# A change to a kernel

A Trainium2 kernel in raw Bass. Each change is traced through the code before it is run; then its result is given, and at the end why.

## The inputs

From the reference program:

~~~python
D_MODEL = 1024
BATCH = 1
SEQ = 1024
DEPTH = 1
N_MEM = 256
HEAD_DIM = 64
MIX_WIDTH = D_MODEL
NSA_HEADS = (MIX_WIDTH // 2) // HEAD_DIM
NSA_KV_GROUPS = 2
NSA_HPG = NSA_HEADS // NSA_KV_GROUPS
NSA_WIDTH = NSA_HEADS * HEAD_DIM
NSA_KV_WIDTH = NSA_KV_GROUPS * HEAD_DIM
CMP_BLOCK = 32
CMP_STRIDE = 16
CMP_HIDDEN = 2 * HEAD_DIM
SEL_BLOCK = 64
SEL_TOPK = 8
WINDOW = 512
Q_BLOCK = 128
RET_HEADS = (MIX_WIDTH - NSA_WIDTH) // HEAD_DIM
RET_WIDTH = RET_HEADS * HEAD_DIM
RET_CHUNK = 128
ROPE_BASE = 10000.0
PROJ_WIDTH = NSA_WIDTH + 6 * NSA_KV_WIDTH + 3 * NSA_HEADS + 4 * RET_WIDTH
PROJ_SPLIT_POINTS = (NSA_WIDTH, NSA_WIDTH + 6 * NSA_KV_WIDTH,
                     NSA_WIDTH + 6 * NSA_KV_WIDTH + 3 * NSA_HEADS)
MEM_HEADS = 4
MEM_WIDTH = MEM_HEADS * HEAD_DIM
N_GROUPS = 4
EXPERTS_PER_GROUP = 8
N_EXPERTS = N_GROUPS * EXPERTS_PER_GROUP
TOP_K_IN_GROUP = 2
EXPERT_FF = D_MODEL // 4
MOE_BLOCK = 128
EPS = 1e-6
NEG_INF = -1e30
FORCE_SCORE = 1e9
~~~

The reference program's inputs, by name, type and shape:

~~~text
x: float32 [1, 1024, 1024]
mem: float32 [1, 256, 1024]
mix_norm: float32 [1, 1024]
w_in: float32 [1, 1024, 3352]
nsa_q_norm: float32 [1, 64]
nsa_kcmp_norm: float32 [1, 64]
nsa_ksel_norm: float32 [1, 64]
nsa_kwin_norm: float32 [1, 64]
cmp_pos_k: float32 [1, 32, 64]
cmp_pos_v: float32 [1, 32, 64]
cmp_k_w1: float32 [1, 2048, 128]
cmp_k_w2: float32 [1, 128, 64]
cmp_v_w1: float32 [1, 2048, 128]
cmp_v_w2: float32 [1, 128, 64]
nsa_out_norm: float32 [1, 512]
ret_out_norm: float32 [1, 512]
w_out: float32 [1, 1024, 1024]
mem_x_norm: float32 [1, 1024]
mem_kv_norm: float32 [1, 1024]
mem_wq: float32 [1, 1024, 256]
mem_wkv: float32 [1, 1024, 512]
mem_q_norm: float32 [1, 64]
mem_k_norm: float32 [1, 64]
mem_wo: float32 [1, 256, 1024]
ffn_norm: float32 [1, 1024]
router_group_w: float32 [1, 1024, 4]
router_group_b: float32 [1, 4]
router_expert_w: float32 [1, 4, 1024, 8]
router_expert_b: float32 [1, 4, 8]
exp_w_gate: float32 [1, 32, 1024, 256]
exp_w_up: float32 [1, 32, 1024, 256]
exp_w_down: float32 [1, 32, 256, 1024]
~~~

## The kernel

This version passes the check below. Parts that the changes do not touch are left out, as marked.

~~~python
from contextlib import ExitStack
import numpy as np
import concourse.bass as bass
from concourse import mybir
F32 = mybir.dt.float32
F32R = mybir.dt.float32r
BF16 = mybir.dt.bfloat16
I32 = mybir.dt.int32
ALU = mybir.AluOpType
ACT = mybir.ActivationFunctionType
AX = mybir.AxisListType
P = 128
D = 1024
S = 1024
KT = D // P
NT = S // P
HD = 64
NH = 8
NG = 2
HPG = NH // NG
PROJ = 3352
NMEM = 256
MH = 4
NC = 64
NCR = 63
CB = 32
CS = 16
NSEL = 16
NE = 32
# ... lines 30 to 64 left out
def bc(ap, shape):
    return ap.to_broadcast(shape)
def heads(ap, n=NH):
    return ap.rearrange("p (h d) -> p h d", h=n)
def phase_project(nc, m, io):
    with ExitStack() as st:
        sem = phase_semaphores(nc, m)
        sb = lambda n, s, d=F32: st.enter_context(nc.sbuf_tensor(n, s, d))
        ps = lambda n: st.enter_context(nc.psum_tensor(n, [P, 512], F32))
# ... lines 74 to 113 left out
        with nc.Block() as block:
# ... lines 115 to 159 left out
            def _(act):
                def load_x(i):
                    if i:
                        act.wait_ge(s["sq"], i)
                    act.dma_start(x[:], xv[i]).then_inc(s["x_in"], 16)
                def square(i):
                    act.wait_ge(s["x_in"], 16 * i + 16)
                    nc.scalar.activation(junk[:], x[:], ACT.Square, accum_out=ssx[:]).then_inc(s["sq"], 1)
                def evac(i, c):
# ... lines 169 to 171 left out
                    nc.scalar.activation(raw[:, c, 0:n], src[:, 0:n], ACT.Copy, scale=xr[:]).then_inc(s["raw"], 1)
                def keep_q(i):
                    act.wait_ge(s["turned"], 5 * i + 3)
                    if i:
                        act.wait_ge(s["qout"], 16 * i)
                    nc.scalar.activation(qT[:], tp[0][:], ACT.Copy, scale=m.qgain[:]).then_inc(s["evac"], 1)
                    act.wait_ge(s["turned"], 5 * i + 4)
# ... lines 179 to 182 left out
                def keep_k(i):
                    act.wait_ge(s["turned"], 5 * i + 5)
                    nc.scalar.activation(kt[:, 1], tp[0][:, 0:256].rearrange("p (a q) -> p a q", a=2), ACT.Copy,
                                         scale=m.gcol[:, 2:3]).then_inc(s["evac"], 1)
                def body(i, last):
# ... lines 188 to 199 left out
                    act.wait_ge(s["turned"], 5 * i + 1)
                    nc.scalar.activation(rqT[:], tp[1][:].rearrange("p (k q) -> p k q", k=4),
                                         ACT.Copy).then_inc(s["evac"], 1)
                    evac(i, Q)
                    act.wait_ge(s["turned"], 5 * i + 2)
                    nc.scalar.activation(rkT[:], tp[0][:].rearrange("p (k q) -> p k q", k=4),
                                         ACT.Copy).then_inc(s["evac"], 1)
# ... lines 207 to 223 left out
            def _(pool):
# ... lines 225 to 241 left out
                def body(i, last):
# ... lines 243 to 249 left out
                    pool.wait_ge(s["ms"], i + 1)
                    nc.gpsimd.tensor_tensor(pw[:], stat[:], m.mhalf[:, 0:12], ALU.pow).then_inc(s["rs"], 1)
# ... lines 252 to 262 left out
            def _(dve):
# ... lines 264 to 274 left out
                def mean_x(i):
                    dve.wait_ge(s["sq"], i + 1)
                    nc.vector.tensor_scalar(xms[:], ssx[:], 1.0 / D, EPS, ALU.mult, ALU.add).then_inc(s["xms"], 1)
                def body(i, last):
# ... lines 279 to 301 left out
                    nc.vector.tensor_scalar(stat[:], stat[:], 1.0 / HD, EPS, ALU.mult, ALU.add).then_inc(s["ms"], 1)
                    dve.wait_ge(s["rs"], i + 1)
                    nc.vector.tensor_tensor(heads(qn[:]), heads(raw[:, Q, :]),
                                            bc(pw[:, 0:8].unsqueeze(2), [P, NH, HD]), ALU.mult).then_inc(s["qn"], 1)
# ... lines 306 to 347 left out
            def _(pe):
                def turn(bank, pieces):
                    for k, p in enumerate(pieces):
                        last = nc.tensor.transpose(tp[bank][:, k * P:(k + 1) * P], p, m.c("ident"))
                    last.then_inc(s["turned"], 1)
# ... lines 353 to 419 left out
def phase_keys(nc, m, io):
    T = 2
    with ExitStack() as st:
        sem = phase_semaphores(nc, m)
        sb = lambda n, s, d=F32: st.enter_context(nc.sbuf_tensor(n, s, d))
        ps = lambda n: st.enter_context(nc.psum_tensor(n, [P, 512], F32))
# ... lines 426 to 450 left out
        with nc.Block() as block:
# ... lines 452 to 461 left out
            def _(act):
# ... lines 463 to 475 left out
                for n in range(4):
                    act.wait_ge(s["turned"], n + 1)
                    t, h = divmod(n, 2)
                    nc.scalar.activation(hT[:, 4 * h:4 * h + 4, t * P:(t + 1) * P],
                                         tp[n % 2][:].rearrange("p (k q) -> p k q", k=4), ACT.Copy
                                                 ).then_inc(s["evac"], 1)
                for t in range(T):
                    act.wait_ge(s["projected"], t + 1)
                    nc.scalar.activation(kv[:, t], pj[t][:], ACT.Copy).then_inc(s["kraw"], 1)
                gates(1)
                act.wait_ge(s["cleared"], 1)
                for t in range(T):
                    act.wait_ge(s["turned"], 4 + t + 1)
                    for half in range(2):
                        r = slice(HD * half, HD * half + HD)
                        nc.scalar.activation(m.kmT[r, :, half, t * P:(t + 1) * P],
                                             tp[t % 2][r, 0:256].rearrange("p (k q) -> p k q", k=2), ACT.Copy,
                                             scale=m.gcol[r, 4:5])
                act.wait_ge(s["cturned"], 1)
                for half in range(2):
                    r = slice(HD * half, HD * half + HD)
                    nc.scalar.activation(m.kcT[r, :, half, 0:NCR],
                                         ctp[r, 0:2 * NCR].rearrange("p (g c) -> p g c", g=NG),
                                         ACT.Copy, scale=m.gcol[r, 5:6])
            @block.gpsimd
            def _(pool):
# ... lines 502 to 508 left out
                pool.wait_ge(s["ms"], 1)
                nc.gpsimd.tensor_tensor(pw[0:NCR], stat[0:NCR], m.mhalf[0:NCR, 0:2], ALU.pow).then_inc(s["rs"], 1)
            @block.vector
            def _(dve):
# ... lines 513 to 533 left out
                done(nc.vector.memset(m.kcT[:], 0.0))
# ... lines 535 to 541 left out
                for t in range(T):
                    nc.vector.scalar_tensor_tensor(mem[:, t], mem[:, t], mpw[:, t:t + 1], gmem[:], ALU.mult,
                                                   ALU.mult).then_inc(s["normed"], 1)
# ... lines 545 to 547 left out
                done(nc.vector.tensor_copy(m.identb[:], m.c("ident")))
# ... lines 549 to 567 left out
                nc.vector.tensor_scalar(stat[0:NCR], stat[0:NCR], 1.0 / HD, EPS, ALU.mult, ALU.add).then_inc(s["ms"], 1)
# ... lines 569 to 571 left out
                dve.wait_ge(s["rs"], 1)
                for dup in range(2):
                    nc.vector.tensor_tensor(kn[0:NCR, :, dup, :], kc[0:NCR],
                                            bc(pw[0:NCR].unsqueeze(2), [NCR, NG, HD]), ALU.mult).then_inc(s["kn"], 1)
            @block.tensor
            def _(pe):
# ... lines 578 to 587 left out
                for n in range(4):
                    t, h = divmod(n, 2)
                    pe.wait_ge(s["normed"], t + 1)
                    if n >= 2:
                        pe.wait_ge(s["evac"], n - 1)
                    for k in range(4):
                        last = nc.tensor.transpose(tp[n % 2][:, k * P:(k + 1) * P],
                                                   mem[:, t, (4 * h + k) * P:(4 * h + k + 1) * P], m.c("ident"))
                    last.then_inc(s["turned"], 1)
# ... lines 597 to 605 left out
                for t in range(T):
                    for k in range(2):
                        last = nc.tensor.transpose(tp[t][:, k * P:(k + 1) * P], mkn[:, t, k * P:(k + 1) * P],
                                                   m.c("ident"))
                    last.then_inc(s["turned"], 1)
# ... lines 611 to 618 left out
                for g in range(NG):
                    last = nc.tensor.transpose(ctp[:, g * NCR:(g + 1) * NCR],
                                               kn[0:NCR, g].rearrange("p a d -> p (a d)"), m.c("ident")[0:NCR, 0:NCR])
# ... lines 622 to 628 left out
def phase_select(nc, m, io):
    with ExitStack() as st:
        sem = phase_semaphores(nc, m)
        sb = lambda n, s, d=F32: st.enter_context(nc.sbuf_tensor(n, s, d))
        ps = lambda n: st.enter_context(nc.psum_tensor(n, [P, 512], F32))
        qT = sb("sq", [P, NT, 512])
# ... lines 635 to 638 left out
        top = sb("stop", [P, NG, 8])
# ... lines 640 to 644 left out
        s = {n: sem("s_" + n) for n in (
            "scored nmax expd probs turned evac outed taken imped impt notsel nturned nevac chain cleared kept rows_in").split()}
# ... lines 647 to 649 left out
        with nc.Block() as block:
            @block.sync
            def _(sp):
                for i in range(NT):
                    sp.dma_start(qT[:, i, :], m.q_d[i]).then_inc(qs[i], 16)
                sp.dma_start(m.tail[:, 0:2 * S + 2], io["chosen"]).then_inc(s["rows_in"], 16)
# ... lines 656 to 658 left out
                for i in range(NT):
                    sp.wait_ge(s["taken"], i + 1)
                    if i:
                        sp.wait_ge(s["kept"], 16 * i)
                    sp.dma_start(m.oc_d[i * P:(i + 1) * P, 0:512], ocmp[i % 2][:]).then_inc(s["kept"], 16)
                sp.wait_ge(s["kept"], 16 * NT)
            @block.gpsimd
            def _(pool):
                pool.wait_ge(s["rows_in"], 16)
                nc.gpsimd.tensor_copy(m.chosen[:].rearrange("p g k -> p (g k)"), m.tail[:, 0:2 * S])
                nc.gpsimd.tensor_copy(m.plain[:], bc(m.tail[:, 2 * S:2 * S + 2].unsqueeze(2), [P, NG, P]))
            @block.tensor
            def _(pe):
                def scores(i):
                    pe.wait_ge(qs[i], 16)
                    if i >= 2:
                        pe.wait_ge(s["expd"], i - 1)
                    for a in range(4):
                        at = slice(a * P, (a + 1) * P)
                        nc.tensor.matmul(sp_[i % 2][:, at], qT[:, i, at], m.kcT[:, a // 2].rearrange("p a c -> p (a c)"),
                                         start=True, stop=False)
                        last = nc.tensor.matmul(sp_[i % 2][:, at], m.identb[:],
                                                bc(m.cbiasb[:, i * NC:(i + 1) * NC].unsqueeze(1), [P, 2, NC]),
                                                start=False, stop=True)
                    last.then_inc(s["scored"], 1)
                def outputs(i):
# ... lines 685 to 687 left out
                    for k in range(4):
                        last = nc.tensor.transpose(tp[i % 2][:, k * P:(k + 1) * P], sc[i % 2][:, k * P:(k + 1) * P],
                                                   m.c("ident"))
                    last.then_inc(s["turned"], 1)
# ... lines 692 to 706 left out
                def unchosen(n):
# ... lines 708 to 710 left out
                    for g in range(NG):
                        last = nc.tensor.transpose(nt[0:NSEL, g * P:(g + 1) * P], m.notsel[:, n, g, :], m.c("ident"))
# ... lines 713 to 723 left out
            def _(act):
                def exponentials(i):
                    act.wait_ge(s["nmax"], i + 1)
                    if i >= 2:
                        act.wait_ge(s["turned"], i - 1)
# ... lines 729 to 733 left out
                    last.then_inc(s["expd"], 1)
                def unchosen(n):
                    act.wait_ge(s["nturned"], n + 1)
                    nc.scalar.activation(m.notselT[0:NSEL, n], nt[0:NSEL, 0:NG * P].rearrange("p (g q) -> p g q", g=NG),
                                         ACT.Copy).then_inc(s["nevac"], 1)
                act.wait_ge(s["cleared"], 1)
                exponentials(0)
                for i in range(NT):
                    if i + 1 < NT:
                        exponentials(i + 1)
                    act.wait_ge(s["turned"], i + 1)
                    if i >= 2:
                        act.wait_ge(s["outed"], i - 1)
                    nc.scalar.activation(pT[i % 2][:], tp[i % 2][:].rearrange("p (k q) -> p k q", k=4),
                                         ACT.Copy).then_inc(s["evac"], 1)
                    act.wait_ge(s["outed"], i + 1)
                    if i >= 2:
                        act.wait_ge(s["kept"], 16 * (i - 1))
                    nc.scalar.activation(ocmp[i % 2][:], oc[i % 2][:], ACT.Copy).then_inc(s["taken"], 1)
# ... lines 753 to 756 left out
            def _(dve):
                done = Chain(dve, s["chain"])
                def maximum(i):
                    dve.wait_ge(s["scored"], i + 1)
                    nc.vector.tensor_reduce(mx[i % 2][:], heads(sp_[i % 2][:]), AX.X, ALU.max,
                                            negate=True).then_inc(s["nmax"], 1)
                def finish(i):
                    dve.wait_ge(s["expd"], i + 1)
                    b, d = heads(sc[i % 2][:]), den[i % 2]
                    if i == 0:
                        done(nc.vector.tensor_tensor(b, b, bc(m.c("cmask")[:, 0:NC].unsqueeze(1), [P, NH, NC]), ALU.mult))
                        done(nc.vector.tensor_reduce(d[:], b, AX.X, ALU.add))
                        done(nc.vector.tensor_scalar(d[:], d[:], 1e-30, None, ALU.max))
                    done(nc.vector.reciprocal(d[:], d[:]))
                    nc.vector.tensor_tensor(b, b, bc(d[:].unsqueeze(2), [P, NH, NC]), ALU.mult).then_inc(s["probs"], 1)
                def choose(i):
                    n = i - first_sel
                    dve.wait_ge(s["imped"], n + 1)
                    a = m.c("impa")[:, i * NSEL:(i + 1) * NSEL].unsqueeze(1)
                    b = m.c("impb")[:, i * NSEL:(i + 1) * NSEL].unsqueeze(1)
# ... lines 777 to 780 left out
                    for g in range(NG):
                        done(nc.vector.max(top[:, g, :], imp[:, g, :]))
                    for g in range(NG):
                        done(nc.vector.match_replace(m.notsel[:, n, g, :], top[:, g, :], imp[:, g, :], TAKEN))
# ... lines 785 to 788 left out
                for i in range(NT):
                    if i + 1 < NT:
                        maximum(i + 1)
                    finish(i)
# ... lines 793 to 795 left out
def attention_slots():
    for i in range(NT):
        for branch, k0, n in ((0, 0, i + 1), (1, max(0, i - 4), min(i + 1, 5))):
            for b in range(n):
                for g in range(NG):
                    yield i, branch, k0, b, n, g
def maximum_pieces(i):
    for h in range(NH):
        for branch, k0, n in ((0, 0, i + 1), (1, max(0, i - 4), min(i + 1, 5))):
            for c in range(0, n, 4):
                yield h, branch, k0, c, min(4, n - c), n
def phase_attend(nc, m, io):
    slots = list(attention_slots())
    pieces = [list(maximum_pieces(i)) for i in range(NT)]
    before = list(m.taken)
    U, J = len(slots), len(slots) // 2
    first_slot = [next(n for n, u in enumerate(slots) if u[0] == i) for i in range(NT)] + [U]
    turn_of, rotation = [], [0]
    for p in pieces:
        turn_of.append(rotation[-1] + len(p))
        rotation.append(turn_of[-1] + 1)
    last_pair, added = {}, [0]
    for n, (i, branch, k0, b, nb, g) in enumerate(slots):
# ... lines 819 to 825 stand in the diff
        i = slots[n][0]
        k, total = n - first_slot[i], first_slot[i + 1] - first_slot[i]
        if i + 1 == NT:
            return range(0), False
        use, count = max(1, total - 2), len(pieces[i + 1])
        return range(count * min(k, use) // use, count * min(k + 1, use) // use), k == total - 1
    def steps_at(j):
        for i in range(NT):
            room = min(STEPS, i + 2)
            for k in range(1, STEPS + 1):
                if last_pair[2 * i + 1] + GATE + -(-k * room // STEPS) == j:
                    yield i, k
    with ExitStack() as st:
        sem = phase_semaphores(nc, m)
        sb = lambda n, s, d=F32: st.enter_context(nc.sbuf_tensor(n, s, d))
        ps = lambda n: st.enter_context(nc.psum_tensor(n, [P, 512], F32))
        qlo = [sb(f"aqlo{b}", [P, NH, P], F32R) for b in range(3)]
        qhi = [sb(f"aqhi{b}", [P, NH, P], F32R) for b in range(3)]
        ocmp = [sb(f"aoc{b}", [P, 512]) for b in range(2)]
        acc = [[sb(f"aacc{branch}{g}", [P, 512]) for g in range(NG)] for branch in range(2)]
        pT = [m.kcvcT[:, b // 2, 512 * (b % 2):512 * (b % 2) + 512] for b in range(4)]
        pT += [m.middle[:, 1024 + 512 * b:1536 + 512 * b] for b in range(2)]
        NB = len(pT)
        oT = [m.middle[:, 512 * b:512 * b + 512] for b in range(2)]
        t1, t2, out = [m.tail[:, k * 512:(k + 1) * 512] for k in range(3)]
# ... lines 851 to 864 stand in the diff
        nc.clear_and_free_semaphores(before)
        ocv = m.oc_d.rearrange("(t p) d -> t p d", p=P)
        def target(n):
            i, branch, k0, b, nb, g = slots[n]
            return acc[branch][g][:] if b == 0 else pT[added[n] % NB]
        with nc.Block() as block:
            @block.sync
            def _(sp):
                def load_q(i):
                    if i >= 3:
                        sp.wait_ge(s["scored"], first_slot[i - 2])
                    q = qlo[i % 3][:].bitcast(F32).rearrange("p (a b) q -> p a b q", b=2)
                    for parity in range(2):
                        for half in range(2):
# ... lines 879 to 904 left out
            def _(pe):
                def marks_of(i, branch, k0, c, n, total):
                    masks = []
                    if branch and i >= 4 and c == 0:
# ... lines 909 to 912 left out
                def maximum(i, p):
                    h, branch, k0, c, n, total = pieces[i][p]
                    f = rotation[i] + p
                    if p == 0:
                        pe.wait_ge(s["hi"], i + 1)
                    if f >= 2:
                        pe.wait_ge(s["read"], f - 1)
                    g = h // HPG
                    kT = m.kwT if branch else m.ksT
                    dst = mx[f % 2]
                    masks = marks_of(i, branch, k0, c, n, total)
                    chosen = not branch and i >= m.first_sel
# ... lines 925 to 932 left out
                    last.then_inc(s["top"], 1)
                def turn_shift(i):
                    f = turn_of[i]
                    pe.wait_ge(s["wide"], i + 1)
                    pe.wait_ge(s["read"], f - 1)
                    nc.tensor.transpose(mx[f % 2][:, 0:P], m.tail[:, 2048:2048 + P],
                                        m.c("ident")).then_inc(s["top"], 1)
                def scores(n):
                    i, branch, k0, b, nb, g = slots[n]
                    first = n == first_slot[i]
                    if first:
                        pe.wait_ge(s["lo"], i + 1)
                    if n >= 2:
                        pe.wait_ge(s["expd"], n - 1)
                    keys = (m.kwT if branch else m.ksT)[:, g, (k0 + b) * P:(k0 + b + 1) * P]
                    dst = sT[n % 2]
                    for j, q in enumerate((qhi, qlo)):
                        nc.tensor.matmul(dst[:], keys, q[i % 3][:, 4 * g:4 * g + 4, :].rearrange("p h q -> p (h q)"),
                                         start=j == 0, stop=False)
                    for at, mask in marks_of(i, branch, k0, b, 1, nb):
                        nc.tensor.matmul(dst[:], mask[:], bc(m.identb[:].unsqueeze(1), [P, 4, P]), start=False, stop=False)
                    if first:
                        pe.wait_ge(s["read"], turn_of[i] + 1)
                    keep = m.plain[:, g, :] if branch else m.chosen[:, g, b * P:(b + 1) * P]
                    nc.tensor.matmul(dst[:], keep, shift[i % 2],
                                     start=False, stop=True).then_inc(s["scored"], 1)
                def values(j):
                    i, branch, k0, b, nb, _ = slots[2 * j]
# ... lines 961 to 967 stand in the diff
                                                start=b == 0, stop=b == nb - 1)
                    last.then_inc(s["valued"], 1)
# ... lines 970 to 983 stand in the diff
                pe.wait_ge(s["ready"], 2)
                for p in range(len(pieces[0])):
                    maximum(0, p)
                turn_shift(0)
                for j in range(J + BACK):
                    if j < J:
                        for n in (2 * j, 2 * j + 1):
                            scores(n)
                            some, turning = share(n)
                            for p in some:
                                maximum(slots[n][0] + 1, p)
                            if turning:
                                turn_shift(slots[n][0] + 1)
                    if 1 <= j <= J:
                        values(j - 1)
                    for x in at_pair(j, DEN):
                        denominators(x)
                    for x in at_pair(j, BACK):
                        turn_back(x)
            @block.scalar
            def _(act):
                def high(i):
                    act.wait_ge(q_in[i % 3], 64 * (i // 3 + 1))
                    nc.scalar.activation(qhi[i % 3][:], qlo[i % 3][:].bitcast(F32), ACT.Copy).then_inc(s["hi"], 1)
                def exponentials(n):
                    i, branch, k0, b, nb, g = slots[n]
                    e = added[n]
                    act.wait_ge(s["scored"], n + 1)
                    if b == 0 and i:
                        act.wait_ge(s["denned"], 2 * (i - 1) + branch + 1)
                    if b and e >= NB:
# ... lines 1015 to 1023 stand in the diff
                        high(i + 2)
            @block.gpsimd
            def _(pool):
                def low(i):
                    pool.wait_ge(s["hi"], i + 1)
                    q = qlo[i % 3][:]
                    nc.gpsimd.tensor_tensor(q, q.bitcast(F32), qhi[i % 3][:], ALU.subtract).then_inc(s["lo"], 1)
                def add(n):
                    i, branch, k0, b, nb, g = slots[n]
                    pool.wait_ge(s["expd"], n + 1)
                    if b == 1:
                        pool.wait_ge(s["valued"], n // 2)
                    else:
                        pool.wait_ge(s["summed"], added[n] - 1)
                    a = acc[branch][g][:]
                    nc.gpsimd.tensor_tensor(a, a, target(n), ALU.add).then_inc(s["summed"], 1)
                def root(i):
                    pool.wait_ge(s["ms"], i + 1)
                    nc.gpsimd.tensor_tensor(pw[:], stat[:], m.mhalf[:, 0:8], ALU.pow).then_inc(s["rs"], 1)
                low(0)
                low(1)
                for j in range(J + GATE + STEPS + 1):
                    for n in (2 * j, 2 * j + 1):
                        if n < U:
# ... lines 1048 to 1054 left out
                    for i, k in steps_at(j):
# ... lines 1056 to 1058 left out
            def _(dve):
                done = Chain(dve, s["chain"])
                def maximum(i, p):
                    h, branch, k0, c, n, total = pieces[i][p]
                    f = rotation[i] + p
                    dve.wait_ge(s["top"], f + 1)
                    nc.vector.tensor_reduce(nm[:, 2 * branch + h // HPG, h % HPG, c // 4:c // 4 + 1], mx[f % 2][:, 0:n * P],
                                            AX.X, ALU.max, negate=True).then_inc(s["read"], 1)
                def widen(i):
                    dve.wait_ge(s["read"], turn_of[i])
                    if i >= m.first_sel:
                        done(nc.vector.tensor_copy(wide[:, 0:2, 16:32], m.notsel[:, i - m.first_sel]))
                    done(nc.vector.tensor_reduce(wide[:, 0:2, 0:4], nm[:, 0:2, :, 0:-(-(i + 1) // 4)], AX.X, ALU.min))
                    nc.vector.tensor_reduce(wide[:, 2:4, 0:4], nm[:, 2:4, :, 0:-(-min(i + 1, 5) // 4)], AX.X,
                                            ALU.min).then_inc(s["wide"], 1)
                def spread(i):
                    f = turn_of[i]
# ... lines 1076 to 1095 stand in the diff
                    g3 = m.gate[:, i * 24:(i + 1) * 24].rearrange("p (h c) -> p c h", c=3)
                    if step == 1:
                        dve.wait_ge(s["gated"], 2 * i + 2)
                        done(nc.vector.tensor_tensor(t1, t1, t2, ALU.add))
                    elif step == 2:
                        dve.wait_ge(oc_in[b], 16 * (i // 2 + 1))
                        done(nc.vector.tensor_tensor(heads(t2), heads(ocmp[b][:]),
                                                     bc(g3[:, 0, :].unsqueeze(2), [P, NH, HD]), ALU.mult))
                        done(nc.vector.tensor_tensor(t1, t1, t2, ALU.add))
                    elif step == 3:
                        done(nc.vector.tensor_tensor(t2, t1, t1, ALU.mult))
                    elif step == 4:
                        done(nc.vector.tensor_reduce(stat[:], heads(t2), AX.X, ALU.add))
                        nc.vector.tensor_scalar(stat[:], stat[:], 1.0 / HD, EPS, ALU.mult,
                                                ALU.add).then_inc(s["ms"], 1)
                    elif step == 5:
                        dve.wait_ge(s["rs"], i + 1)
                        done(nc.vector.tensor_tensor(heads(t1), heads(t1), bc(pw[:].unsqueeze(2), [P, NH, HD]),
                                                     ALU.mult))
                    else:
                        if i:
                            dve.wait_ge(s["oout"], 16 * i)
# ... lines 1118 to 1124 stand in the diff
                widen(0)
                spread(0)
                for j in range(J + GATE + STEPS + 1):
                    for n in (2 * j, 2 * j + 1):
                        if n < U:
                            i = slots[n][0] + 1
                            some, turning = share(n)
                            for p in some:
                                maximum(i, p)
                                if p == len(pieces[i]) - 1:
# ... lines 1135 to 1143 stand in the diff
                        gate(x)
AGE = dict(A=0, B=1, C=2, D=3, E=4, F=5)
ORDER = "EFDCBA"
TURNS = dict(A=2, B=2, C=1, D=2, E=1, F=2)
def phase_mix(nc, m, io):
    steps = [[(X, st - AGE[X]) for X in ORDER if 0 <= st - AGE[X] < NT] for st in range(NT + 5)]
    use, f = {}, 0
    for step in steps:
        for X, t in step:
            use[X, t] = f
            f += TURNS[X]
    with ExitStack() as st:
        sem = phase_semaphores(nc, m)
        sb = lambda n, s, d=F32: st.enter_context(nc.sbuf_tensor(n, s, d))
        ps = lambda n, w=512: st.enter_context(nc.psum_tensor(n, [P, w], F32))
        o = [sb(f"xo{b}", [P, D]) for b in range(2)]
        gx, gf = sb("xgx", [P, D]), sb("xgf", [P, D])
# ... lines 1161 to 1172 left out
        qb, ov = ps("xqb"), ps("xov")
        s = {n: sem("x_" + n) for n in (
            "w_in turned evac mmA mmB mmC mmD mmE mmF x1 x2 sqA sqE msA msE msB rsA rsE rsB h1 h3 h3out qraw qn nmax "
            "expd om lg chain late_in").split()}
# ... lines 1177 to 1180 left out
        with nc.Block() as block:
            @block.sync
            def _(sp):
                def load(t):
                    if t >= 2:
                        sp.wait_ge(s["turned"], use["A", t - 2] + 2)
# ... lines 1187 to 1209 left out
            def _(pe):
                def turn(X, t):
                    f = use[X, t]
                    src = dict(A=lambda k: o[t % 2][:, k * P:(k + 1) * P], B=lambda k: h1[:, k * P:(k + 1) * P],
                               C=lambda k: qn[:, k * P:(k + 1) * P],
                               D=lambda k: pr[:].rearrange("p h c -> p (h c)")[:, k * P:(k + 1) * P],
                               E=lambda k: om[:, k * P:(k + 1) * P], F=lambda k: h3[:, k * P:(k + 1) * P])[X]
                    if X == "A":
                        pe.wait_ge(o_in[t % 2], 32 * (t // 2 + 1))
                    else:
                        ready, n = dict(B=(s["h1"], 1), C=(s["qn"], 1), D=(s["expd"], MH), E=(s["om"], 1), F=(s["h3"], 1))[X]
                        pe.wait_ge(ready, n * (t + 1))
                    for j in range(TURNS[X]):
                        if f + j >= 2:
                            pe.wait_ge(s["evac"], f + j - 1)
                        for k in range(4 if TURNS[X] == 2 else 2):
                            last = nc.tensor.transpose(tp[(f + j) % 2][:, k * P:(k + 1) * P], src(4 * j + k),
                                                       m.c("ident"))
                        last.then_inc(s["turned"], 1)
# ... lines 1229 to 1233 left out
                def product(X, t):
# ... lines 1235 to 1258 left out
                    elif X == "C":
                        if t:
                            pe.wait_ge(s["expd"], MH * t)
# ... lines 1262 to 1265 left out
                    elif X == "D":
                        if t:
                            pe.wait_ge(s["om"], t)
                        for h in range(MH):
                            for k in range(2):
                                last = nc.tensor.matmul(ov[:, h * HD:(h + 1) * HD], turned_to[X][:, 2 * h + k, :],
# ... lines 1272 to 1281 left out
            def _(act):
                counts = dict(A=(s["mmA"], 2), B=(s["mmB"], 1), C=(s["mmC"], 1), D=(s["mmD"], 1), E=(s["mmE"], 2), F=(s["mmF"], 1))
                def evac(X, t):
# ... lines 1285 to 1288 left out
                    for j in range(TURNS[X]):
                        act.wait_ge(s["turned"], f + j + 1)
                        k = 4 if TURNS[X] == 2 else 2
                        nc.scalar.activation(turned_to[X][:, 4 * j:4 * j + k, :],
                                             tp[(f + j) % 2][:, 0:k * P].rearrange("p (k q) -> p k q", k=k), ACT.Copy,
                                             scale=m.mqgain[:] if X == "C" else 1.0).then_inc(s["evac"], 1)
                def work(X, t):
# ... lines 1296 to 1301 left out
                    elif X == "B":
                        act.wait_ge(s["mmB"], t + 1)
                        nc.scalar.activation(qraw[:], qb[:, 0:256], ACT.Copy).then_inc(s["qraw"], 1)
                    elif X == "C":
                        act.wait_ge(s["nmax"], t + 1)
                        for h in range(MH):
                            nc.scalar.activation(pr[:, h, :], sc[:, h * NMEM:(h + 1) * NMEM], ACT.Exp,
                                                 bias=nm[:, h:h + 1], accum_out=den[:, h:h + 1]).then_inc(s["expd"], 1)
# ... lines 1310 to 1328 left out
            def _(pool):
                for step in steps:
                    for X, t in step:
                        if X in "ABE":
                            ms, rs, a, b, n = dict(A=(s["msA"], s["rsA"], msA, rsA, 1), B=(s["msB"], s["rsB"], stq, pwq, 4),
                                                   E=(s["msE"], s["rsE"], msE, rsE, 1))[X]
                            pool.wait_ge(ms, t + 1)
                            nc.gpsimd.tensor_tensor(b[:], a[:], m.mhalf[:, 0:n], ALU.pow).then_inc(rs, 1)
            @block.vector
            def _(dve):
# ... lines 1339 to 1350 left out
                def choose(t):
# ... lines 1352 to 1354 left out
                    G, E = m.lg[:, t, 0:4], m.lg[:, t, 4:36].rearrange("p (g e) -> p e g", g=4)
                    hottest(G, m.gmax[:, t:t + 1], 4, key[:, 0:4], m.ghot[:, t, :])
                    done(nc.vector.tensor_tensor(big[:].rearrange("p (g e) -> p e g", g=4), E,
                                                 bc(m.ghot[:, t, :].unsqueeze(1), [P, EG, 4]), ALU.mult))
                    done(nc.vector.tensor_reduce(e8[:], big[:].rearrange("p (g e) -> p e g", g=4), AX.X, ALU.add))
                    hottest(e8[:], m.top[:, 0, t:t + 1], EG, key[:], m.ehot[:, 0, t, :])
                    done(nc.vector.scalar_tensor_tensor(e8[:], m.ehot[:, 0, t, :], TAKEN, e8[:], ALU.mult, ALU.add))
                    hottest(e8[:], m.top[:, 1, t:t + 1], EG, key[:], m.ehot[:, 1, t, :])
                def work(X, t):
                    if X == "A":
# ... lines 1365 to 1370 left out
                        if t:
                            dve.wait_ge(s["turned"], use["B", t - 1] + 2)
                        nc.vector.scalar_tensor_tensor(h1[:], m.x1[:, t, :], rsA[:], gx[:], ALU.mult,
                                                       ALU.mult).then_inc(s["h1"], 1)
                    elif X == "B":
# ... lines 1376 to 1380 left out
                        if t:
                            dve.wait_ge(s["turned"], use["C", t - 1] + 1)
                        nc.vector.tensor_tensor(heads(qn[:], MH), heads(qraw[:], MH),
                                                bc(pwq[:].unsqueeze(2), [P, MH, HD]), ALU.mult).then_inc(s["qn"], 1)
                    elif X == "C":
                        dve.wait_ge(s["mmC"], t + 1)
                        if t:
                            dve.wait_ge(s["expd"], MH * t)
                        nc.vector.tensor_reduce(nm[:], heads(sc[:], MH), AX.X, ALU.max, negate=True
                                ).then_inc(s["nmax"], 1)
                    elif X == "D":
                        dve.wait_ge(s["mmD"], t + 1)
                        if t:
                            dve.wait_ge(s["turned"], use["E", t - 1] + 1)
                        nc.vector.tensor_tensor(heads(om[:], MH), heads(ov[:, 0:256], MH),
                                                bc(rden[:].unsqueeze(2), [P, MH, HD]), ALU.mult).then_inc(s["om"], 1)
                    elif X == "E":
# ... lines 1398 to 1402 left out
                        if t:
                            dve.wait_ge(s["turned"], use["F", t - 1] + 2)
# ... lines 1405 to 1411 left out
                for step in steps:
                    for X, t in step:
                        if X == "D":
                            dve.wait_ge(s["expd"], MH * (t + 1))
                            done(nc.vector.reciprocal(rden[:], den[:]))
# ... lines 1417 to 1424 left out
def phase_route(nc, m, io):
    with ExitStack() as st:
        sem = phase_semaphores(nc, m)
        sb = lambda n, s, d=F32: st.enter_context(nc.sbuf_tensor(n, s, d))
        ps = lambda n, w=512: st.enter_context(nc.psum_tensor(n, [P, w], F32))
        gs, d = m.gexp, m.dexp
        hot = sb("rhot", [P, 2, NT, NE])
        both = sb("rboth", [P, NT, NE])
        runs = sb("rruns", [P, NT + 1, NE])
        posf, prod = sb("rposf", [P, NT, NE]), sb("rprod", [P, 2, NT, NE])
        over, ovend, ovst, ones = [sb("r" + n, [P, NE]) for n in "over ovend ovst one".split()]
        cmp_ = sb("rcmp", [P, NE, 16])
        pos, ov, ex, q, item, row = [sb("rt" + n, [P, 2, NT]) for n in "pos ov ex q item row".split()]
# ... lines 1438 to 1445 left out
        with nc.Block() as block:
# ... lines 1447 to 1453 left out
            def _(pe):
                pe.wait_ge(s["both"], 1)
                rows = both[:].rearrange("p t e -> p (t e)")
                nc.tensor.matmul(pp[:, 0:256], m.c("before"), rows, start=True, stop=True)
                nc.tensor.matmul(tot[:, 0:256], m.c("ones"), rows, start=True, stop=True).then_inc(s["counted"], 1)
# ... lines 1459 to 1465 left out
            def _(dve):
                done = Chain(dve, s["chain"])
                tt, ts, red = nc.vector.tensor_tensor, nc.vector.tensor_scalar, nc.vector.tensor_reduce
                for k in range(2):
                    done(tt(hot[:, k].rearrange("p t (g e) -> p t g e", g=4),
                            bc(m.ghot[:].unsqueeze(3), [P, NT, 4, EG]),
                            bc(m.ehot[:, k].unsqueeze(2), [P, NT, 4, EG]), ALU.mult))
                tt(both[:], hot[:, 0], hot[:, 1], ALU.add).then_inc(s["both"], 1)
                tt(gs[:], m.lg[:, :, 0:4], bc(m.gmax[:].unsqueeze(2), [P, NT, 4]), ALU.subtract).then_inc(s["gs"], 1)
                tt(d[:], m.top[:, 1], m.top[:, 0], ALU.subtract).then_inc(s["d"], 1)
                done(nc.vector.memset(runs[:, 0, :], 0.0))
                done(nc.vector.memset(ones[:], 1.0))
                done(tt(prod[:], hot[:], bc(m.c("eid").unsqueeze(1).unsqueeze(1), [P, 2, NT, NE]), ALU.mult))
# ... lines 1479 to 1485 left out
                done(tt(cmp_[:, :, 0:7], bc(runs[:, NT, :].unsqueeze(2), [P, NE, 7]),
                        bc(thr.unsqueeze(1), [P, NE, 7]), ALU.is_gt))
                done(red(over[:], cmp_[:, :, 0:7], AX.X, ALU.add))
                done(nc.vector.tensor_tensor_scan(ovend[:], ones[:], over[:], 0.0, ALU.mult, ALU.add))
                done(tt(ovst[:], ovend[:], over[:], ALU.subtract))
                for dst, table in ((pos, bc(posf[:].unsqueeze(1), [P, 2, NT, NE])),
                                   (ov, bc(ovst[:].unsqueeze(1).unsqueeze(1), [P, 2, NT, NE]))):
# ... lines 1493 to 1508 left out
                for b in range(2 * NT // PART):
                    c = slice(b * PART, (b + 1) * PART)
                    tt(rhot[:, c], bc(m.c("iota").unsqueeze(1), [P, PART, P]),
                       bc(flat(row)[:, c].unsqueeze(2), [P, PART, P]), ALU.is_equal).then_inc(s["rhot"], 1)
# ... lines 1513 to 1527 left out
def phase_experts(nc, m, io):
    with ExitStack() as st:
        sem = phase_semaphores(nc, m)
        sb = lambda n, s, d=F32: st.enter_context(nc.sbuf_tensor(n, s, d))
        ps = lambda n, w=512: st.enter_context(nc.psum_tensor(n, [P, w], F32))
# ... lines 1533 to 1547 left out
        kept = [sem("e_k0"), sem("e_k1")]
# ... lines 1549 to 1551 left out
        with nc.Block() as block:
            @block.sync
            def _(sp):
                last_round = rounds(sp)
                def store(b, k):
                    sp.wait_ge(s["y0"], 4 * b + k + 1)
                    sp.wait_ge(s["y1"], 4 * b + k + 1)
                    sp.dma_start(yv[4 * b + k], y[k % 2][:]).then_inc(kept[k % 2], 16)
# ... lines 1560 to 1568 left out
            def _(pool):
                last_round = rounds(pool)
                def gather(b, k, first=False):
                    if not first:
                        pool.wait_ge(s["turned"], 2 * (4 * b + k - 1))
# ... lines 1574 to 1585 left out
                for p in range(2):
                    pool.wait_ge(kept[p], 32 * last_round + 32)
# ... lines 1588 to 1594 left out
            def _(pe):
                def turn_x(b, k):
                    pe.wait_ge(got[k % 2], 32 * b + 16 * (k // 2) + 16)
                    for j in range(2):
# ... lines 1599 to 1602 left out
                        last.then_inc(s["turned"], 1)
# ... lines 1604 to 1613 left out
                def body(b):
                    for k in range(SLOTS):
# ... lines 1616 to 1622 left out
                        last.then_inc(s["gated"], 1)
# ... lines 1624 to 1636 left out
            def keep_y(eng, half, copy, b, k, sem_):
                eng.wait_ge(s["down"], 4 * b + k + 1)
                if not (isinstance(b, int) and b == 0 and k < 2):
                    eng.wait_ge(kept[k % 2], 32 * b + 16 * (k // 2))
                copy(y[k % 2][:, 512 * half:512 * half + 512], yp[half][:]).then_inc(sem_, 1)
            def take_x(eng, half, copy, b, k, sem_):
                eng.wait_ge(s["turned"], 2 * (4 * b + k) + half + 1)
# ... lines 1644 to 1646 left out
            def _(act):
                copy = lambda o, a: nc.scalar.activation(o, a, ACT.Copy)
                def body(b):
                    for k in range(SLOTS):
                        n = 4 * b + k
                        act.wait_ge(s["gated"], n + 1)
# ... lines 1653 to 1680 left out
def phase_combine(nc, m, io, out):
    with ExitStack() as st:
# ... lines 1683 to 1688 left out
        added, gone, ready, chain = sem("g_added"), sem("g_out"), sem("g_idx"), sem("g_chain")
        with nc.Block() as block:
            @block.gpsimd
            def _(pool):
                pool.wait_ge(ready, 1)
                for n in range(2 * NT):
                    t, k = divmod(n, 2)
                    if n >= NB:
                        pool.wait_ge(added, n - NB + 1)
# ... lines 1698 to 1701 left out
            def _(dve):
                nc.vector.tensor_copy(idx[:], m.slot[:]).then_inc(ready, 1)
# ... lines 1704 to 1710 left out
                for n in range(2 * NT):
                    t, k = divmod(n, 2)
                    dve.wait_ge(got[n % NB], 16 * (n // NB) + 16)
                    if k:
                        dve.wait_ge(added, n)
                    nc.vector.scalar_tensor_tensor(m.x1[:, t, :], y[n % NB][:], m.wts[:, k, t:t + 1], m.x1[:, t, :],
                                                   ALU.mult, ALU.add).then_inc(added, 1)
            @block.sync
            def _(sp):
                ov = out.rearrange("b (t p) d -> (b t) p d", p=P)
                for t in range(NT):
                    sp.wait_ge(added, 2 * t + 2)
                    sp.dma_start(ov[t], m.x1[:, t, :]).then_inc(gone, 16)
                sp.wait_ge(gone, 16 * NT)
def build(nc, io, out):
    with ExitStack() as st:
        sb = lambda n, s, d=F32: st.enter_context(nc.sbuf_tensor(n, s, d))
        sem = lambda n: st.enter_context(nc.semaphore(n))
# ... lines 1729 to 1755 left out
        m.tail = m.arena[:, 4 * W:]
# ... lines 1757 to 1783 left out
        m.gmax, m.ghot, m.top = sb("gmax", [P, NT]), sb("ghot", [P, NT, 4]), sb("top", [P, 2, NT])
# ... lines 1785 to 1804 left out
def middle_tables():
# ... lines 1806 to 1821 left out
    ov = np.minimum(c0[None] + CB, s0[:, None] + HD) - np.maximum(c0[None], s0[:, None])
# ... lines 1823 to 1896 left out
~~~

## The check

Each version is built for the chip and then run in the instruction-level simulator with its race detector on. The run must end, and the outputs must be finite and agree with the reference within bounds. A version can fail by a data race, a semaphore race, a deadlock, NaN or inf, wrong values, a read of memory that it has not written, or a refusal by the build. The simulator fills memory that was never written with NaN and refuses most reads of bytes that still belong to an earlier tile.

## Change 1, to the kernel above

~~~diff
--- before.py
+++ after.py
@@ -819,7 +819,7 @@
         last_pair[2 * i + branch] = n // 2
         added.append(added[-1] + (b > 0))
     X = 2 * NT
-    DEN, NORM, BACK, GATE = 2, 3, 4, 5
+    DEN, KEEP, BACK, GATE = 2, 3, 4, 5
     at_pair = lambda j, lag: [x for x in range(X) if last_pair[x] + lag == j]
     STEPS = 6
     def share(n):
@@ -851,14 +851,16 @@
         shift = [m.tail[:, 1536 + 256 * b:1792 + 256 * b].bitcast(BF16) for b in range(2)]
         nm = sb("anm", [P, 4, 4, 2])
         wide = m.tail[:, 2048:2048 + P].rearrange("p (c k) -> p c k", c=4)
-        ones = m.tail[:, 2048 + P:2048 + P + HD]
+        unit = sb("aunit", [P, HD + HPG - 1])
+        dT = [m.kcT[:, b].rearrange("p a c -> p (a c)") for b in range(2)]
+        w = sb("aw", [P, NG, HPG])
         stat, pw = sb("astat", [P, 8]), sb("apw", [P, 8])
         mx = [ps("amx0"), ps("amx1")]
         sT = [ps("ast0"), ps("ast1")]
         ov = [ps("aov0"), ps("aov1")]
         dn, tp = ps("adn"), ps("atp")
         s = {n: sem("a_" + n) for n in (
-            "ready hi lo top read wide scored expd valued summed denned normed turned gated ocg added sq ms rs out "
+            "ready hi lo top read wide scored expd valued summed denned kept turned gated ms rs out "
             "oout chain spare").split()}
         q_in = [sem(f"a_q{b}") for b in range(3)]
         oc_in = [sem("a_oc0"), sem("a_oc1")]
@@ -961,7 +963,7 @@
                     v = m.vw if branch else m.vs
                     pe.wait_ge(s["expd"], 2 * j + 2)
                     if b == 0 and i:
-                        pe.wait_ge(s["normed"], 2 * (i - 1) + branch + 1)
+                        pe.wait_ge(s["kept"], 4 * (i - 1) + 2 * branch + 2)
                     for g in range(NG):
                         at = (k0 + b) * P + g * HD
                         last = nc.tensor.matmul(ov[branch][g * HD:(g + 1) * HD, :], v[:, at:at + HD], target(2 * j + g),
@@ -970,14 +972,17 @@
                 def denominators(x):
                     pe.wait_ge(s["summed"], added[2 * last_pair[x] + 2])
                     if x:
-                        pe.wait_ge(s["normed"], x)
-                    for g in range(NG):
-                        last = nc.tensor.matmul(dn[g * HD:(g + 1) * HD, :], ones, acc[x % 2][g][:], start=True, stop=True)
+                        pe.wait_ge(s["kept"], 2 * x)
+                    for r in range(HPG):
+                        for g in range(NG):
+                            last = nc.tensor.matmul(dn[g * HD:(g + 1) * HD, 0:P], unit[:, HPG - 1 - r:HPG - 1 - r + HD],
+                                                    acc[x % 2][g][:, r * P:(r + 1) * P], start=r == 0, stop=r == HPG - 1)
                     last.then_inc(s["denned"], 1)
                 def turn_back(x):
-                    pe.wait_ge(s["normed"], x + 1)
+                    pe.wait_ge(s["kept"], 2 * x + 2)
                     if x:
                         pe.wait_ge(s["gated"], x)
+                    nc.tensor.transpose(dn[:, P:2 * P], dT[x % 2], m.c("ident"))
                     for r in range(HPG):
                         last = nc.tensor.transpose(tp[:, r * P:(r + 1) * P], oT[x % 2][:, r * P:(r + 1) * P], m.c("ident"))
                     last.then_inc(s["turned"], 1)
@@ -1015,9 +1020,20 @@
                         act.wait_ge(s["summed"], e - NB + 1)
                         act.wait_ge(s["valued"], next(k for k in range(U) if added[k + 1] == e - NB + 1) // 2 + 1)
                     nc.scalar.activation(target(n), sT[n % 2][:], ACT.Exp).then_inc(s["expd"], 1)
+                def keep(x):
+                    act.wait_ge(s["denned"], x + 1)
+                    if x >= 2:
+                        act.wait_ge(s["turned"], x - 1)
+                    nc.scalar.activation(oT[x % 2], ov[x % 2][:], ACT.Copy).then_inc(s["kept"], 1)
+                    nc.scalar.activation(dT[x % 2], dn[:, 0:P], ACT.Copy).then_inc(s["kept"], 1)
                 for i in range(3):
                     high(i)
-                for n in range(U):
+                for n in range(U + 2 * KEEP):
+                    if n % 2:
+                        for x in at_pair(n // 2, KEEP):
+                            keep(x)
+                    if n >= U:
+                        continue
                     exponentials(n)
                     i = slots[n][0]
                     if n == (first_slot[i] + first_slot[i + 1]) // 2 and 3 <= i + 2 < NT:
@@ -1076,20 +1092,16 @@
                     dve.wait_ge(s["top"], f + 1)
                     nc.vector.tensor_tensor(shift[i % 2].rearrange("p (h q) -> p h q", h=4), bc(mx[f % 2][:, 0:P].unsqueeze(1), [P, 4, P]),
                                             bc(m.c("hmask").unsqueeze(2), [P, 4, P]), ALU.mult).then_inc(s["read"], 1)
-                def normalise(x):
-                    dve.wait_ge(s["denned"], x + 1)
-                    if x >= 2:
-                        dve.wait_ge(s["turned"], x - 1)
-                    done(nc.vector.reciprocal(oT[x % 2], dn[:]))
-                    nc.vector.tensor_tensor(oT[x % 2], ov[x % 2][:], oT[x % 2], ALU.mult).then_inc(s["normed"], 1)
                 def gate(x):
                     i, branch = divmod(x, 2)
                     g3 = m.gate[:, i * 24:(i + 1) * 24].rearrange("p (g h c) -> p c g h", c=3, g=NG)
                     t = (t1, t2)[branch]
                     dve.wait_ge(s["turned"], x + 1)
+                    done(nc.vector.reciprocal(w[:], dn[:, P:2 * P].rearrange("p (g k) -> p g k", g=NG)[:, :, 0:HPG]))
+                    done(nc.vector.tensor_tensor(w[:], w[:], g3[:, 1 + branch], ALU.mult))
                     nc.vector.tensor_tensor(t.rearrange("p (g h d) -> p g h d", g=NG, h=HPG),
                                             tp[:].rearrange("p (h g d) -> p g h d", g=NG, h=HPG),
-                                            bc(g3[:, 1 + branch].unsqueeze(3), [P, NG, HPG, HD]),
+                                            bc(w[:].unsqueeze(3), [P, NG, HPG, HD]),
                                             ALU.mult).then_inc(s["gated"], 1)
                 def finish(i, step):
                     b = i % 2
@@ -1118,7 +1130,8 @@
                         nc.vector.tensor_tensor(out, t1, m.gout[:], ALU.mult).then_inc(s["out"], 1)
                         dve.wait_ge(s["out"], i + 1)
                 nc.vector.memset(wide, 0.0).then_inc(s["ready"], 1)
-                nc.vector.memset(ones, 1.0).then_inc(s["ready"], 1)
+                done(nc.vector.memset(unit[:], 0.0))
+                nc.vector.memset(unit[:, HPG - 1:HPG], 1.0).then_inc(s["ready"], 1)
                 dve.wait_ge(s["ready"], 2)
                 for p in range(len(pieces[0])):
                     maximum(0, p)
@@ -1135,9 +1148,6 @@
                                     widen(i)
                             if turning:
                                 spread(i)
-                        if n == 2 * j:
-                            for x in at_pair(j, NORM):
-                                normalise(x)
                     for i, k in steps_at(j):
                         finish(i, k)
                     for x in at_pair(j, GATE):
~~~

### Trace

1. The hunks in order:
 - Constants: NORM=3 becomes KEEP=3; DEN, BACK and GATE stay 2, 4, 5.
 - Allocation: `unit` [128,67], `dT` over `m.kcT`, `w` [128,2,4]; `ones` goes; semaphore `kept` comes in, and `normed`, `ocg`, `added`, `sq` go.
 - `values`: the wait for `ov` becomes a `kept` threshold.
 - `denominators`: eight matmuls into `dn[...,0:P]`. `turn_back`: a new transpose into `dn[:,P:2*P]`.
 - ACT: `keep` copies `ov` to `oT` and `dn[:,0:P]` to `dT`; the loop grows by 2*KEEP.
 - DVE: `normalise` goes; `gate` reads `dn[:,P:2*P]` and writes `w`.
 - Set-up: memsets of `unit`. DVE loop: the `normalise` call goes.

2. Pair numbers. Each (g0, g1) slot pair is one j. Tile 0 gives last_pair 0, 1; tile 1 gives 3, 5; tile 2 gives 8, 11; tile 3 gives 15, 19; tile 7 gives 60, 65. So U=132 and J=66.

3. Is the padded-column arithmetic right? Only column 3 of `unit` is 1. For r=0 the slice is 3:67, with the one at output row 0; for r=3 it is 0:64, with the one at row 3. Row g*64+r therefore holds the sum for head r of group g, and the other rows add zero. The transpose puts it at column g*64+r, and `[:, :, 0:HPG]` selects exactly those columns. The values agree with `g3` [P,g,h]. Unselected columns are zeros and are not inverted.

4. Do the start flags lose a partial sum? r=0 starts for g=0 in quadrants 0 and 1, then for g=1 in quadrants 2 and 3. The Trainium skill (PSUM page) confines the clear to the quadrants written, so the two groups stay apart. The new transpose comes only after a whole `denominators` call in PE program order, so it interrupts no open group. This closes.

5. Is `dT` a legal, written home? `m.kcT[:, b]` holds 2*64=128 columns, as the matmul operand in `phase_select` shows, and `memset(m.kcT[:])` covers it. `keep` writes all 128 partitions before `turn_back`, which waits for `kept` 2x+2. Reuse by x waits for `turned` x-1, that is, `turn_back(x-2)`. This is covered by `if x >= 2: act.wait_ge(s["turned"], x - 1)`.

6. Do the `kept` counts and the loop close? x=0 gives 1, 2; x=1 gives 3, 4; x=15 ends at 32. `values` for i=1, branch 0 waits for 2, and for branch 1 waits for 4: 4(i-1)+2*branch+2 is 2x+2 for the previous tile's same branch. ACT reaches x=15 at n//2=68, n=137, the last trip of U+6=138. `values(2)` at PE j=3 needs `keep(0)`, which ACT issues at n=7 before `exponentials(7)`; `denominators(0)` was issued at j=2 and score 6 is already issued. `keep(2)` at n=13 needs `turn_back(0)` at j=4. `turn_back(1)` at j=5 needs `gate(0)`, which DVE issues at j=5 after maxima that PE has issued by then. No cycle appears in these trips.

7. `unit` is memset to 0, chained by `done`, then set to 1 in one column with `ready`; PE waits for `ready` 2. The write to `w` in `gate` is chained before each next read. Both close.

8. Bank `dn` now has two halves, and three engines use it: PE writes 0:P and P:2P, ACT reads 0:P, DVE reads P:2P. `ps` gives [P,512] fp32, exactly one 2 KiB bank, so both halves share a bank and all four quadrants. Are all accesses ordered by bank?

9. `keep(1)` against `turn_back(0)`. `denominators(1)` is at PE j=1+2=3 and raises `denned` to 2. ACT reaches `keep(1)` at n//2=4, n=9, waits for `denned` 2, and reads `dn[:,0:P]`. PE at j=4 issues scores 8 and 9 (the latter waits for `expd` 8), `values(3)` (waits for `expd` 8), then `turn_back(0)`. That one waits for `kept` 2x+2=2, met by `keep(0)`, with no `gated` wait at x=0. It then writes `dn[:,P:2*P]`.

10. Could another wait of PE cover `keep(1)`? `keep(1)` stands after `exponentials(8)` and before `exponentials(9)`. `expd` 8 is reached by `exponentials(7)`, before `keep(1)`. Only `kept` 4 or `expd` 10 would cover it; `values(4)`, at j=5, asks for those, after the transpose. Maxima of the next tile wait on DVE's `read`, and no printed DVE line up to j=4 waits for `keep(1)`. In the other direction, `keep(1)` skips the `turned` wait because x<2. So an ACT read and a PE write of one bank, all quadrants, are unordered.

11. `gate(0)` against `keep(1)`: `gate(0)` waits only for `turned` 1 and reads `dn[:,P:2*P]` on DVE, while ACT may still read `dn[:,0:P]`. The Trainium skill (PSUM page) counts ScalarE read with VectorE read in one bank and quadrant as a collision, even at disjoint columns.

12. `denominators(x+1)` against `gate(x)`, at the tail: x=14 turns at j=64 and is read by `gate(14)`, DVE j=65. `denominators(15)` at j=67 waits for `summed` and `kept` 30. `share` returns no maxima for the last tile, so no `read` wait ties PE to DVE there, and `gated` 15 is asked for only by `turn_back(15)` at j=69. PE then writes `dn[:,0:P]` with no order against DVE's read of `dn[:,P:2*P]`. This is a second unordered pair. The old `dn` had one reader, `normalise`, and `normed` ordered PE's next write.

13. Weighing. Values, counts, space growth (about 300 bytes) and slot reuse hold. The fault is placing the transposed denominators in the same bank as the sums: `kept` and `turned` protect each half separately, while the collision rule counts by bank and quadrant. The pair met first is `keep(1)` with `turn_back(0)`, present in the ordering whatever the timing; bytes are disjoint, so wrong values are less likely than a race report. The forecast is a bank conflict reported as a data race, with some doubt left over whether the detector judges by order or by actual overlap.

Verdict before the run: it fails with a data race (chance of passing: 15 in 100).

### Result

The version failed with a data race.

~~~text
PsumBankConflict: PSUM bank conflict (core 0): PE WRITE(adn) and the earlier Activation READ(adn) both use PSUM bank 6, partitions 0-31, and nothing orders them: the earlier instruction is Activation instruction #253 and engine PE is only synchronized with Activation instructions through #249.
Prior Instruction I-4763 : ACT Activation out=[dt.float32@kcT_set+128:[[256, 128], [1, 128]]] in=[dt.float32@adn_set:[[512, 128], [1, 128]], 0, 1, 0] func=ActivationFunctionType.Copy  update:S[a_kept]++1
Current Instruction I-3257 :  PE Matmult wait:S[a_kept]>=2 out=[dt.float32@adn_set+128:[[512, 128], [1, 128]]] in=[dt.float32@early_set:[[768, 128], [1, 128]], dt.float32@kcT_set:[[256, 128], [1, 128]]] start_tensor_calc=True stop_tensor_calc=True is_transpose=True tile_size=(128, 128) tile_position=(0, 0) 
~~~

## Trying a fix

Steps 9 and 10 found this: PE's transpose into `adn+128`, waiting for `a_kept>=2`, is ordered only through Activation #249, while `keep(1)`'s read is #253 in bank 6. Steps 11 and 12 add DVE. The repair must remove the transpose and DVE's read from `dn`.

~~~diff
--- before.py
+++ after.py
@@ -852,6 +852,6 @@
         nm = sb("anm", [P, 4, 4, 2])
         wide = m.tail[:, 2048:2048 + P].rearrange("p (c k) -> p c k", c=4)
-        unit = sb("aunit", [P, HD + HPG - 1])
-        dT = [m.kcT[:, b].rearrange("p a c -> p (a c)") for b in range(2)]
+        unit = sb("aunit", [P, 1])
+        dT = [m.kcT[:, b].rearrange("p a c -> p (a c)")[:, 0:NH] for b in range(2)]
         w = sb("aw", [P, NG, HPG])
         stat, pw = sb("astat", [P, 8]), sb("apw", [P, 8])
@@ -976,6 +976,7 @@
                     for r in range(HPG):
                         for g in range(NG):
-                            last = nc.tensor.matmul(dn[g * HD:(g + 1) * HD, 0:P], unit[:, HPG - 1 - r:HPG - 1 - r + HD],
-                                                    acc[x % 2][g][:, r * P:(r + 1) * P], start=r == 0, stop=r == HPG - 1)
+                            c = g * HPG + r
+                            last = nc.tensor.matmul(dn[:, c:c + 1], acc[x % 2][g][:, r * P:(r + 1) * P], unit[:],
+                                                    start=True, stop=True)
                     last.then_inc(s["denned"], 1)
                 def turn_back(x):
@@ -983,5 +984,4 @@
                     if x:
                         pe.wait_ge(s["gated"], x)
-                    nc.tensor.transpose(dn[:, P:2 * P], dT[x % 2], m.c("ident"))
                     for r in range(HPG):
                         last = nc.tensor.transpose(tp[:, r * P:(r + 1) * P], oT[x % 2][:, r * P:(r + 1) * P], m.c("ident"))
@@ -1025,6 +1025,7 @@
                     if x >= 2:
                         act.wait_ge(s["turned"], x - 1)
+                        act.wait_ge(s["gated"], x - 1)
                     nc.scalar.activation(oT[x % 2], ov[x % 2][:], ACT.Copy).then_inc(s["kept"], 1)
-                    nc.scalar.activation(dT[x % 2], dn[:, 0:P], ACT.Copy).then_inc(s["kept"], 1)
+                    nc.scalar.activation(dT[x % 2], dn[:, 0:NH], ACT.Copy).then_inc(s["kept"], 1)
                 for i in range(3):
                     high(i)
@@ -1098,5 +1099,6 @@
                     t = (t1, t2)[branch]
                     dve.wait_ge(s["turned"], x + 1)
-                    done(nc.vector.reciprocal(w[:], dn[:, P:2 * P].rearrange("p (g k) -> p g k", g=NG)[:, :, 0:HPG]))
+                    dve.wait_ge(s["kept"], 2 * x + 2)
+                    done(nc.vector.reciprocal(w[:], dT[x % 2].rearrange("p (g k) -> p g k", g=NG)))
                     done(nc.vector.tensor_tensor(w[:], w[:], g3[:, 1 + branch], ALU.mult))
                     nc.vector.tensor_tensor(t.rearrange("p (g h d) -> p g h d", g=NG, h=HPG),
@@ -1131,6 +1133,5 @@
                         dve.wait_ge(s["out"], i + 1)
                 nc.vector.memset(wide, 0.0).then_inc(s["ready"], 1)
-                done(nc.vector.memset(unit[:], 0.0))
-                nc.vector.memset(unit[:, HPG - 1:HPG], 1.0).then_inc(s["ready"], 1)
+                nc.vector.memset(unit[:], 1.0).then_inc(s["ready"], 1)
                 dve.wait_ge(s["ready"], 2)
                 for p in range(len(pieces[0])):
~~~

Using `acc` as the stationary operand puts each denominator on its query's partition, column 4g+r, so `dn` keeps one writer, PE, and one reader, ACT, ordered by `denned` and `kept`. DVE reads the copy in SBUF; `gated` x-1 guards its reuse. For x=2, `keep` comes at pair 6 and `gate(0)` at pair 5, so no cycle is seen. The remaining risk is the one-column fp32 matmul or a left-out line, both modest. Chance of passing: 87 in 100.

The patched version passed the check.

The run confirms that the patch cures the reported fault; it was not run on a chip. "must remove the transpose and DVE's read" is too strong: ordering them would also serve. "Steps 11 and 12 add DVE" holds for step 12. The padded `unit` slices and the transposed denominators are given up. `gated` x-1 makes ACT wait for DVE; the `kept` wait in `gate`, already implied by `turned`, and no hunk was tested alone.

## Why change 1 failed

Disjoint columns do not help: the Trainium skill's PSUM page sets the collision rule by bank and quadrant.

Before the change, `dn` had only `normalise` as reader, and `normed` held back PE's next write.

A chip could be harmed: the page reports `PSUM_COLLISION`, and mostly wrong data for colliding readers, when such accesses overlap in time.

The trace in hindsight. The forecast was right. Steps 9 and 10 decided it, with the same pair as the message.

Step 11 is false: "`gate(0)` waits only for `turned` 1 and reads `dn[:,P:2*P]` on DVE, while ACT may still read". At j=5 DVE runs `spread(2)` before `gate(0)`. Its `top` comes from `turn_shift(2)`, issued after `scores(11)` waited for `expd` 10. `exponentials(9)` gives that count, after `keep(1)` on ACT's FIFO queue, so this pair is ordered.

Step 12's second pair, `gate(14)` against `denominators(15)`, holds by the printed waits, but no run reported it. The patched version lacks it, since `gate` reads `dT` in SBUF and not `dn`. The result settles step 13's doubt: the checker judges by order, with the columns disjoint.

To carry over. When a change puts a second result in spare columns of a PSUM bank, check every pair of engines on that bank and quadrant, including work for x+1 against work still pending for x, instead of checking each column range alone.
